# A change to a kernel

A Trainium2 kernel in raw Bass. Each change is traced through the code before it is run; then its result is given, and at the end why.

## The inputs

From the reference program:

~~~python
D_MODEL = 1024
BATCH = 1
SEQ = 128
DEPTH = 1
DEC_BATCH = 1
DEC_SEQ = 256
PAST_LEN = 128
GRID_W = 64
EPS = 1e-6
N_MOD = 6
A_HEADS = 8
A_HEAD_DIM = 64
A_V_DIM = 2 * A_HEAD_DIM
A_QK_W = A_HEADS * 2 * A_HEAD_DIM
A_V_W = A_HEADS * A_V_DIM
Q_BLOCK = 128
ROPE_BASE = 10000.0
S_INNER = 2 * D_MODEL
S_HEADDIM = 64
S_HEADS = S_INNER // S_HEADDIM
S_GROUPS = 4
S_HPG = S_HEADS // S_GROUPS
S_STATE = 128
S_CONV = 3
S_CHUNK = 128
S_CONV_CH = S_INNER + 2 * S_GROUPS * S_STATE
N_EXPERTS = 16
EC_FACTOR = 2
D_FF = 2 * D_MODEL
IN_SIZES = (A_QK_W, A_QK_W, A_V_W, S_INNER, S_CONV_CH, 2 * S_HEADS, 2 * D_MODEL)
IN_SPLIT = tuple(sum(IN_SIZES[:i + 1]) for i in range(len(IN_SIZES) - 1))
IN_WIDTH = sum(IN_SIZES)
kernel_name = 'hybrid_diffattn_ssd_ec_diffusion_step'
~~~

The reference program's inputs, by name, type and shape:

~~~text
x_prompt: float32 [1, 128, 1024]
x_sample: float32 [1, 256, 1024]
cache_k: float32 [1, 1, 128, 8, 128]
cache_v: float32 [1, 1, 128, 8, 128]
state_ssd: float32 [1, 1, 2, 32, 64, 128]
c: float32 [1, 1024]
c_ctx: float32 [1024]
w_ada: float32 [1, 1024, 6144]
b_ada: float32 [1, 6144]
g_pre_mix: float32 [1, 1024]
g_post_mix: float32 [1, 1024]
g_pre_ffn: float32 [1, 1024]
g_post_ffn: float32 [1, 1024]
w_in: float32 [1, 1024, 10304]
lam_q1: float32 [1, 64]
lam_k1: float32 [1, 64]
lam_q2: float32 [1, 64]
lam_k2: float32 [1, 64]
w_subln: float32 [1, 128]
conv_w: float32 [1, 3, 3072]
conv_b: float32 [1, 3072]
dt_bias: float32 [1, 2, 32]
a_log: float32 [1, 2, 32]
d_skip: float32 [1, 32]
w_ssd_norm: float32 [1, 2048]
w_o_attn: float32 [1, 1024, 1024]
w_o_ssd: float32 [1, 2048, 1024]
w_out: float32 [1, 1024, 1024]
w_router: float32 [1, 1024, 16]
w_gate: float32 [1, 16, 1024, 2048]
w_up: float32 [1, 16, 1024, 2048]
w_down: float32 [1, 16, 2048, 1024]
~~~

## The kernel

This version passes the check below. Parts that the changes do not touch are left out, as marked.

~~~python
import math
from contextlib import ExitStack
import numpy as np
import concourse.bass as bass
from concourse import mybir
F32 = mybir.dt.float32
U32 = mybir.dt.uint32
ALU = mybir.AluOpType
ACT = mybir.ActivationFunctionType
AX = mybir.AxisListType
P = 128
NT = 3
NTOK = NT * P
D = 1024
KT = D // P
EPS = 1e-6
CW = 512
A_HEADS, A_HD, A_VD = 8, 64, 128
S_INNER, S_HEADS, S_HD, S_GROUPS, S_STATE = 2048, 32, 64, 4, 128
S_HPG = S_HEADS // S_GROUPS
NE, CAP_P, CAP_S, D_FF = 16, 16, 32, 2048
CAP = CAP_P + CAP_S
HALF = P // 2
GE = 4
# ... lines 25 to 28 left out
PAD = NTOK + 1
TOK = (0, P + 1, 2 * P + 1)
FF_SLOTS = 6
C_ID, C_TF, C_TB, C_PM, C_ON, C_COS, C_SIN, C_IO, C_SEL, C_END = 0, 128, 256, 384, 512, 640, 896, 1152, 1154, 1156
def shape_constants():
# ... lines 34 to 38 left out
    half, nf = A_HD // 2, A_HD // 4
    for d in range(P):
        if d % half < nf:
# ... lines 42 to 48 left out
    axis = (i % A_HD) // half
# ... lines 50 to 57 left out
class Count:
    def __init__(self, eng, sem):
        self.eng, self.sem, self.n = eng, sem, 0
    def do(self, ins):
        self.n += 1
        return ins.then_inc(self.sem, 1)
    def settle(self):
        self.eng.wait_ge(self.sem, self.n)
def build(nc, t_in, t_out, consts, scratch):
    ctx = ExitStack()
    with ctx:
        arena = ctx.enter_context(nc.sbuf_tensor("arena", [P, 53184], F32))
        psum = ctx.enter_context(nc.psum_tensor("psum", [P, 8, 512], F32))
        sems = {}
        def sem(name):
            if name not in sems:
                sems[name] = ctx.enter_context(nc.semaphore(name))
            return sems[name]
        def at(kib, *shape):
            n = int(np.prod(shape))
            off = int(kib * 256)
            assert off + n <= 53184, (kib, shape)
            v = arena[:, off:off + n]
            if len(shape) == 1:
                return v
            names = "abcd"[:len(shape)]
            return v.rearrange(f"p ({' '.join(names)}) -> p {' '.join(names)}",
                               **{k: s for k, s in zip(names[1:], shape[1:])})
        slots = [at(16 * s, KT, CW) for s in range(FF_SLOTS)]
        cst = at(96, C_END)
        ident, tri_f, tri_b = cst[:, C_ID:C_ID + P], cst[:, C_TF:C_TF + P], cst[:, C_TB:C_TB + P]
        perm, ones = cst[:, C_PM:C_PM + P], cst[:, C_ON:C_ON + P]
# ... lines 90 to 104 left out
        gpost = small(2 * KT, 2)
# ... lines 106 to 110 left out
        lam_in, lam_t = at(58, 4, A_HD), small(8)
# ... lines 112 to 114 left out
        h1T = at(110, KT, NTOK)
        mergedT = at(122, KT, NTOK)
# ... lines 117 to 133 left out
        st_out = at(90.75, 2, 512)
        BC = at(134, 8, PAD)
        BTM = at(146.25, NT, 512)
        oT = at(152.25, 16, NTOK)
        csT = at(152.25, 2, NT, P)
        ebuf = at(176.25, 4, S_HPG, P)
        gsT = at(192.25, KT, NTOK)
        qT = at(134, A_HEADS, NTOK)
        kT = at(146, A_HEADS, 512)
        vT = at(162, 4, D)
        oTa = at(178, A_HEADS, NTOK)
        gaT = at(190, KT, NTOK)
        k_out = at(202, D)
        rope_raw = at(64, 2, 2 * P)
        rope_tmp = at(66, 2 * P)
        ck_raw = at(67, D)
        prob = at(71, 2, 2, NTOK)
        amix = at(77, 2, NTOK)
        aT = at(80, 2, NTOK)
        o_sb = at(83, 4, P)
        o_junk = at(85, P)
        proj_tmp = at(86, 2, NTOK)
        x = at(110, NT, D)
        hT = at(122, 16, HALF)
# ... lines 158 to 174 stand in the diff
        Gt_p, Gt_s = at(164, 4, P), at(166, 4, 2 * P)
# ... lines 176 to 181 stand in the diff
        def cols(w, c, k=0):
            return w[k * D:(k + 1) * D, c:c + CW].rearrange("(k p) n -> p k n", p=P)
        chunks = []
        def add(w, c, k=0):
            chunks.append(cols(w, c, k))
        for j in range(4):
            add(w_ada, j * CW)
        add(w_in, B0)
        add(w_in, C0)
        for g in range(S_GROUPS):
            add(w_in, X0 + g * CW)
            add(w_in, Z0 + g * CW)
        for j in range(2):
            add(w_in, GS0 + j * CW)
        for j in range(2):
            for k in range(2):
                add(t_in["w_o_ssd"][0], j * CW, k)
        for c in (Q0, K0, V0, GA0):
            for j in range(2):
                add(w_in, c + j * CW)
        for j in range(4, 12):
            add(w_ada, j * CW)
        for w in ("w_o_attn", "w_out"):
            for j in range(2):
                add(t_in[w][0], j * CW)
# ... lines 207 to 215 left out
        beside_attn = {2 + 3 * n: p for n, p in enumerate(
# ... lines 217 to 219 left out
        def _(pe):
            n_p, n_x, n_w, n_t = [0], [0], [0], [0]
            AT["chunk_end"] = []
            def p_written():
                pe.wait_ge(sem("p_free"), n_p[0])
            def x_written():
                pe.wait_ge(sem("x_free"), n_x[0])
            def p_bank(k=1):
                n = n_p[0]
                n_p[0] += k
                if n + k > 4:
                    pe.wait_ge(sem("p_free"), n + k - 4)
                return psum[:, n % 4] if k == 1 else None
            def p_done(mm):
                mm.then_inc(sem("p_ready"), 1)
            def x_bank():
                n = n_x[0]
                n_x[0] += 1
                if n >= 4:
                    pe.wait_ge(sem("x_free"), n - 3)
                return psum[:, 4 + n % 4]
            def x_done(mm):
                mm.then_inc(sem("x_ready"), 1)
# ... lines 243 to 247 left out
            def chunk_used():
                AT["chunk_end"].append(("p_ready", n_p[0]))
            def cm_tile(w, ct, src=None, last=False):
                src = h1T if src is None else src
                b = p_bank()
                for k in range(KT):
                    mm = pe.matmul(b[:, 0:NTOK], w[:, k, ct * P:(ct + 1) * P], src[:, k, :],
                                   start=k == 0, stop=k == KT - 1)
                p_done(mm)
                if last:
                    chunk_used()
            def tm_tile(w, t, src=None, last=False):
                src = h1T if src is None else src
                b = p_bank()
# ... lines 262 to 264 left out
                p_done(mm)
                if last:
                    chunk_used()
            def ada():
                w = chunk()
                b = p_bank()
# ... lines 271 to 274 left out
                p_done(mm)
                chunk_used()
                ada_at.append(n_p[0])
            def ada_cm(j):
                pe.wait_ge(sem("p_free"), ada_at[j])
                b = x_bank()
# ... lines 281 to 283 left out
                x_done(mm)
# ... lines 285 to 287 left out
            def transposes(pairs):
                b = x_bank()
                at_ = 0
                for src in pairs:
                    rows, width = src.shape[0], int(np.prod(src.shape[1:]))
                    mm = pe.transpose(b[0:width, at_:at_ + rows], src, ident[0:rows, 0:rows])
                    at_ += rows
                x_done(mm)
# ... lines 296 to 317 left out
            for ts in ((0,), (1, 2)):
                b = p_bank()
                for i, t in enumerate(ts):
# ... lines 321 to 323 left out
                p_done(mm)
            AT["dt"] = n_p[0]
# ... lines 326 to 338 left out
            b = x_bank()
# ... lines 340 to 342 left out
            x_done(mm)
            b = x_bank()
            mm = pe.matmul(b[:, 0:NT * 64], ones, tmp_a[:, :, :], start=True, stop=True)
            x_done(mm)
            for d, tri in ((0, tri_f), (1, tri_b)):
                b = x_bank()
# ... lines 349 to 351 left out
                x_done(mm)
# ... lines 353 to 375 left out
            for u, (g, t) in enumerate(units):
                if t == 0:
                    pe.wait_ge(sem("t_used"), x_items[g])
                    for tt in range(NT):
                        transposes([xs[:, c, TOK[tt]:TOK[tt] + P] for c in range(4)])
# ... lines 381 to 384 left out
                b = x_bank()
                mm = pe.matmul(b[:, 0:P], BC[:, g, TOK[t]:TOK[t] + P], BC[:, 4 + g, TOK[t]:TOK[t] + P],
                               start=True, stop=True)
                x_done(mm)
                if t == 0:
                    for d in range(2):
                        pe.wait_ge(sem("xdec_ready"), 4 * g + d + 1)
                        pe.wait_ge(sem("x_free"), btm_at)
                        b = x_bank()
# ... lines 394 to 396 left out
                        x_done(mm)
                        AT.setdefault("st", []).append(n_x[0])
                if t == 1:
                    for d in range(2):
                        pe.wait_ge(sem("xdec_ready"), 4 * g + 2 + d + 1)
                        b = x_bank()
                        mm = pe.matmul(b[:, :], BTM[:, 1 + d, g * P:(g + 1) * P], xdec[:, d, :],
                                       start=True, stop=True)
                        x_done(mm)
# ... lines 406 to 411 left out
                b = x_bank()
# ... lines 413 to 417 left out
                x_done(mm)
                if t:
                    if t == 1:
                        pe.wait_ge(sem("x_free"), hT1_at)
                    for d in range(2):
                        fresh = (t == 1) == (d == 0)
                        b = x_bank()
                        mm = pe.matmul(b[:, :], BC[:, 4 + g, TOK[t]:TOK[t] + P],
                                       h0T[:, d, :] if fresh else hT1[:, d, :], start=True, stop=True)
                        x_done(mm)
            back_to_cm(len(units) - 1)
            AT["gs"] = n_p[0]
            x_written()
            for j in range(2):
                n0 = n_p[0]
                p_bank(4)
                for k2 in range(2):
                    w = chunk()
                    for ct in range(4):
                        for k in range(KT):
                            mm = pe.matmul(psum[:, (n0 + ct) % 4, 0:NTOK], w[:, k, ct * P:(ct + 1) * P],
                                           oT[:, k2 * KT + k, :], start=k2 == 0 and k == 0,
                                           stop=k2 == 1 and k == KT - 1)
                        if k2 == 1:
                            p_done(mm)
# ... lines 443 to 447 left out
            def rope(i):
                pe.wait_ge(sem("p_free"), AT["q"] + i + 1)
                b = x_bank()
                x_done(pe.matmul(b[:, 0:2 * P], perm, rope_raw[:, i % 2, :], start=True, stop=True))
            AT["q"] = n_p[0]
# ... lines 453 to 471 left out
            AT["v"] = n_p[0]
            pairs = [(h, t) for h in range(A_HEADS) for t in range(NT)]
            NA = len(pairs)
            assert n_p[0] % 2 == 0
            AT["attn"] = n_p[0]
            pe.wait_ge(sem("rope_done"), 2 * A_HEADS)
            pe.wait_ge(sem("x_free"), AT["ck"])
            pe.wait_ge(sem("p_free"), AT["v"])
# ... lines 480 to 483 left out
            def scores(i):
                h, t = pairs[i]
                k0, kn = (0, P) if t == 0 else (P, NTOK)
                n = n_p[0]
                AT.setdefault("scores", []).append(n)
                p_bank(2)
                for m in range(2):
                    r = slice(m * A_HD, (m + 1) * A_HD)
                    mm = pe.matmul(psum[:, (n + m) % 4, 0:kn], qT[r, h, t * P:(t + 1) * P],
                                   kT[r, h, k0:k0 + kn], start=True, stop=True)
                    p_done(mm)
            late = []
            scores(0)
            for i in range(NA + 5):
# ... lines 498 to 508 left out
                        ada()
                        late.append(n)
                if 2 <= i <= NA + 1:
                    h, t = pairs[i - 2]
                    pe.wait_ge(sem("a_ready"), i - 1)
                    transposes([amix[:, i % 2, c * P:(c + 1) * P] for c, _ in key_blocks(t)])
                    aT_at.append(n_x[0])
                if 3 <= i <= NA + 2:
                    h, t = pairs[i - 3]
                    pe.wait_ge(sem("x_free"), aT_at[i - 3])
                    b = x_bank()
                    kb = key_blocks(t)
                    for c, vb in kb:
                        mm = pe.matmul(b[:, 0:P], aT[:, (i - 3) % 2, c * P:(c + 1) * P],
                                       vT[:, vb, h * P:(h + 1) * P], start=c == 0, stop=c == len(kb) - 1)
                    x_done(mm)
                if i >= 5:
                    pe.wait_ge(sem("on_ready"), i - 4)
                    transposes([o_sb[:, (i - 5) % 4, :]])
            AT["attn_end"] = n_p[0]
            AT["oTa"] = n_x[0]
            x_written()
            for _ in range(2):
                w = chunk()
                for ct in range(4):
# ... lines 534 to 548 stand in the diff
                    tm_tile(w, t, src=mergedT, last=t == 2)
            spread()
            pe.wait_ge(sem("xn2_ready"), NT)
            for k in range(KT):
                transposes([xn[:, t, k * P:(k + 1) * P] for t in range(NT)])
            x_written()
            pe.wait_ge(sem("wr_in"), 16)
            b = x_bank()
            for t in range(NT):
                for k in range(KT):
                    mm = pe.matmul(b[:, t * NE:(t + 1) * NE], h2T[:, k, t * P:(t + 1) * P], wr[:, k, :],
                                   start=k == 0, stop=k == KT - 1)
# ... lines 561 to 566 stand in the diff
                x_done(pe.matmul(b[:, 0:n], ones[0:NE, :], idx_blk[0:NE, 0:n], start=True, stop=True))
            x_written()
            for k in range(KT):
                b = x_bank()
                x_done(pe.matmul(b[:, 0:NE * CAP_P], xn[:, 0, k * P:(k + 1) * P], S_p, start=True, stop=True))
                b = x_bank()
                pe.matmul(b[:, :], xn[:, 1, k * P:(k + 1) * P], S_s[:, 0, :], start=True, stop=False)
                x_done(pe.matmul(b[:, :], xn[:, 2, k * P:(k + 1) * P], S_s[:, 1, :], start=False, stop=True))
# ... lines 575 to 581 stand in the diff
                for i in range(GE):
                    pe.wait_ge(sem("xe_ready"), g * GE + (i + 1))
# ... lines 584 to 589 stand in the diff
                    for c in range(12):
                        s = (c + 2) % FF_SLOTS
                        if c == 8:
                            h_to_cm(3)
                            pe.wait_ge(sem("hT_done"), g * 16 + (4 * i + 5))
                        pe.wait_ge(sem(f"ff_slot{s}"), g * 128 + (32 * i + 16 * (c // 6 + 1)))
                        w = slots[s]
                        if c < 8:
                            j, up = c // 2, c % 2
                            bank, src, k0 = 2 * up + j % 2, xe, 0
                            if not up:
                                pe.wait_ge(sem("h_done"), g * 16 + (4 * i + j + 1))
                        else:
                            j, up = (c - 8) // 2, c % 2
                            bank, src, k0 = 5 + j, hT, KT * up
                            if not up:
                                pe.wait_ge(sem(f"d_free{j}"), g * GE + (i + 1))
                        first, last = c < 8 or not up, c < 8 or up
                        for k in range(KT):
                            for q in range(2):
                                mm = pe.matmul(psum[HALF * q:HALF * (q + 1), bank, 0:2 * P], src[:, k0 + k, :],
                                               w[:, k, 2 * P * q:2 * P * (q + 1)], start=bool(first and k == 0),
                                               stop=bool(last and k == KT - 1), tile_position=(0, HALF * q))
                        if c < 8:
                            mm.then_inc(sem("gu_ready" if up else "ff_used"), 1)
                            if up and j:
                                h_to_cm(j - 1)
# ... lines 617 to 632 stand in the diff
            for n, src in enumerate(chunks):
                if n >= 2:
                    name, value = AT["chunk_end"][n - 2]
                    sp.wait_ge(sem(name), value)
                sp.dma_start(slots[n % 2], src).then_inc(sem(f"w_in_slot{n % 2}"), 16)
            wg, wu, wd = t_in["w_gate"][0], t_in["w_up"][0], t_in["w_down"][0]
            def expert_chunk(e, c):
                w, c0, k0 = ((wg, wu)[c % 2], c // 2, 0) if c < 8 else (wd, (c - 8) // 2, c % 2)
                return w[e, k0 * D:(k0 + 1) * D, c0 * CW:(c0 + 1) * CW].rearrange("(k p) n -> p k n", p=P)
            def load(e, c):
                s = (c + 2) % FF_SLOTS
                sp.dma_start(slots[s], expert_chunk(e, c)).then_inc(sem(f"ff_slot{s}"), 16)
            def wait_used(e, c):
                if c >= 8 and c % 2:
                    sp.wait_ge(sem(f"d_ready{(c - 8) // 2}"), e + 1)
                elif c % 2:
                    sp.wait_ge(sem("gu_ready"), e * 4 + (c // 2 + 1))
                else:
                    sp.wait_ge(sem("ff_used"), e * 6 + (c // 2 + 1))
            for c in range(12):
                if c == 0:
                    sp.wait_ge(sem("ssd_over"), 1)
                if c == 2:
                    sp.wait_ge(sem("attn_over"), 1)
# ... lines 657 to 661 left out
            with sp.Fori(1, NE) as e:
# ... lines 663 to 667 left out
        def _(pool):
# ... lines 669 to 671 left out
            for i, name in enumerate(("lam_q1", "lam_k1", "lam_q2", "lam_k2")):
# ... lines 673 to 679 left out
            def store(dst, src, waits):
                pool.wait_ge(sem(waits[0]), waits[1])
                n_store[0] += 1
                pool.dma_start(dst, src).then_inc(sem("stored"), 16)
            for t in range(NT):
                power(stat[:, t:t + 1], stat[:, 4 + t:5 + t], ("ms_ready", t + 1))
            pool.wait_ge(sem("x_free"), AT["csT"])
# ... lines 687 to 708 left out
            for u, (g, t) in enumerate(units):
# ... lines 710 to 729 left out
            store(t_out["v"][0, 0].rearrange("s h d -> s (h d)"), vT[:, 0, :], ("p_free", AT["v"]))
# ... lines 731 to 747 left out
        def _(act):
            n_p, n_t, n_c = [0], [0], [0]
            use_of_conv = []
            def p_take():
                n = n_p[0]
                n_p[0] += 1
                act.wait_ge(sem("p_ready"), n + 1)
                return psum[:, n % 4]
            def p_free(ins):
                return ins.then_inc(sem("p_free"), 1)
# ... lines 758 to 761 left out
            def rows(dst, at_, src, n, s):
                act.dma_start(dst[at_:at_ + n, :], src.rearrange("(a p) -> a p", p=P)).then_inc(sem(s), 16)
# ... lines 764 to 766 left out
            for i, name in enumerate(("g_pre_mix", "g_post_mix", "g_pre_ffn", "g_post_ffn")):
# ... lines 768 to 774 left out
            act.wait_ge(sem("x_free"), 1)
            act.activation(junk1[:, 0:16], vec_a[:, 80:96], ACT.Tanh, scale=0.5).then_inc(sem("cond_t"), 1)
# ... lines 777 to 781 left out
            def ada(j):
                b = p_take()
                if j >= 2:
                    act.wait_ge(sem("x_ready"), AT["ada_x"][j - 2])
                p_free(act.activation(mod_rows[:, j % 2, :], b[:, :], ACT.Copy))
            for j in range(4):
                ada(j)
            def conv_in(i, ch):
                b = p_take()
# ... lines 791 to 793 left out
                act.activation(r[:, 1:P + 1], b[:, 0:P], ACT.Copy)
                p_free(act.activation(r[:, P + 2:PAD + 1], b[:, P:NTOK], ACT.Copy))
                act.wait_ge(sem("p_free"), n_p[0])
                act.activation(cc, r[:, 1:PAD + 1], ACT.Identity, scale=vec_b[:, 24 + ch:25 + ch],
# ... lines 798 to 803 left out
            def z_in(g, t):
                b = p_take()
                p_free(act.activation(zs2[:, g % 2, t, :], b[:, :], ACT.Copy, scale=0.5))
                return n_p[0]
            def z_tanh(g, t, n):
                act.wait_ge(sem("p_free"), n)
                t_write()
                act.activation(th, zs2[:, g % 2, t, :], ACT.Tanh).then_inc(sem("t_ready"), 1)
            def items(todo):
                prev = None
                for it in [*todo, None]:
# ... lines 815 to 821 left out
                    elif it:
                        b = p_take()
                        p_free(act.activation(gsT[:, it[1], :], b[:, 0:NTOK], ACT.Tanh, scale=0.5))
# ... lines 825 to 831 left out
            act.wait_ge(sem("x_free"), 2)
            items([("x", 4 + j, c_) for j in range(2) for c_ in range(4)])
            act.wait_ge(sem("dtp_in"), 48)
            for lo, n in ((0, 1), (1, 2)):
                b = p_take()
                p_free(act.activation(dt[:, lo:lo + n, :], b[:, 0:64 * n].rearrange("p (t h) -> p t h", h=64), ACT.Copy))
# ... lines 838 to 848 left out
            act.activation(lam_t[:, 2:4], lam_t[:, 0:2], ACT.Exp).then_inc(sem("lam_exp"), 1)
            for u, (g, t) in enumerate(units):
# ... lines 851 to 858 left out
            for i in range(KT):
                b = p_take()
# ... lines 861 to 864 left out
                p_free(act.activation(proj_tmp[:, i % 2, :], b[:, 0:NTOK], ACT.Copy, scale=0.5))
            for i in range(2 * A_HEADS):
                b = p_take()
# ... lines 868 to 872 left out
                dst = qT[:, h, 0:P] if i < A_HEADS else kT[:, h, 0:P]
                act.activation(dst, b[:, 0:P], ACT.Copy)
                p_free(act.activation(rope_raw[:, i % 2, :], b[:, P:NTOK], ACT.Copy))
            for j in range(2):
                for t in range(NT):
                    b = p_take()
                    vb = 0 if t == 0 else t + 1
                    p_free(act.activation(vT[:, vb, j * CW:(j + 1) * CW], b[:, :], ACT.Copy))
            def exps(i):
                kn = P if i % NT == 0 else NTOK
# ... lines 883 to 885 left out
                for m in range(2):
                    b = p_take()
                    p_free(act.activation(prob[:, i % 2, m, 0:kn], b[:, 0:kn], ACT.Exp, scale=A_HD ** -0.5,
                                          bias=neg_max[:, i % 2, m:m + 1], accum_out=row_sum[:, i % 2, m:m + 1]))
            exps(0)
            for i in range(A_HEADS * NT):
                if i + 1 < A_HEADS * NT:
                    exps(i + 1)
                for kind, n in beside_attn.get(i, []):
                    if kind == "ga":
                        b = p_take()
                        p_free(act.activation(gaT[:, n, :], b[:, 0:NTOK], ACT.Tanh, scale=0.5))
                    else:
                        ada(n)
            for i in range(KT):
                b = p_take()
                if i >= 2:
                    act.wait_ge(sem("merged_ready"), KT + i - 1)
                p_free(act.activation(proj_tmp[:, i % 2, :], b[:, 0:NTOK], ACT.Copy, scale=0.5))
            act.wait_ge(sem("x_free"), AT["oTa"])
            for j in range(2):
                for t in range(NT):
                    b = p_take()
                    p_free(act.activation(y[:, t, j * CW:(j + 1) * CW], b[:, :], ACT.Copy))
            act.wait_ge(sem("p_free"), n_p[0])
            act.wait_ge(sem("attn_over"), 1)
            for t in range(NT):
                act.activation(xn[:, t, :], y[:, t, :], ACT.Square, accum_out=stat[:, 32 + t:33 + t]).then_inc(sem("sq_ready"), 1)
            for t in range(NT):
                act.wait_ge(sem("xnew_ready"), t + 1)
# ... lines 916 to 921 stand in the diff
                for i in range(GE):
                    for j in range(4):
                        act.wait_ge(sem("gu_ready"), g * 16 + (4 * i + j + 1))
                        act.wait_ge(sem("h_done"), g * 16 + (4 * i + j + 1))
# ... lines 926 to 942 stand in the diff
                               accum_out=stat[:, 32 + t:33 + t]).then_inc(sem("sq_ready"), 1)
        @block.vector
        def _(dve):
            c = Count(dve, sem("dve_step"))
            n_x, n_t, n_c = [0], [0], [0]
            z_at = {}
            def x_take():
                n = n_x[0]
                n_x[0] += 1
                dve.wait_ge(sem("x_ready"), n + 1)
                return psum[:, 4 + n % 4]
            def x_free(ins):
                return ins.then_inc(sem("x_free"), 1)
            def link(ins):
                c.do(ins)
                c.settle()
            def x_settle():
                dve.wait_ge(sem("x_free"), n_x[0])
            def wide(v, n):
                return v.unsqueeze(2).broadcast_to([v.shape[0], v.shape[1], n])
            b = x_take()
            x_free(dve.tensor_copy(vec_a, b[:, 0:96]))
            b = x_take()
            dve.tensor_scalar(vec_b[:, 0:96], b[:, 0:96], 0.5, None, ALU.mult)
# ... lines 967 to 989 left out
            dve.tensor_reduce(lam_t[:, 0:2], lam_in[:, 0:4:2, :], AX.X, ALU.add).then_inc(sem("lam_dot"), 1)
# ... lines 991 to 994 left out
            def affine(dst, sc, sh, gain):
                dve.scalar_tensor_tensor(dst[:, 0:KT, :], mod[:, sc:sc + KT, :], 1.0, wide(vec_a[:, gain:gain + KT], 2),
                                         ALU.add, ALU.mult)
                link(dve.tensor_copy(dst[:, KT:2 * KT, :], mod[:, sh:sh + KT, :]))
# ... lines 999 to 1002 left out
            dve.memset(lam_t[:, 7:8], 0.0)
            def to_cm(dst, aff):
                for k in range(KT):
                    b = x_take()
                    dve.tensor_scalar(dst[:, k, 0:P], b[:, 0:P], aff[:, k, 0:1], aff[:, KT + k, 0:1], ALU.mult, ALU.add)
                    x_free(dve.tensor_scalar(dst[:, k, P:NTOK], b[:, P:NTOK], aff[:, k, 1:2], aff[:, KT + k, 1:2],
# ... lines 1009 to 1020 left out
            def conv_out(i, dst):
                dve.wait_ge(sem("t_ready"), n_t[0] + 1)
                n_t[0] += 1
                dve.scalar_tensor_tensor(dst, th[:, 0:PAD], 1.0, conv2[:, i % 2], ALU.add, ALU.mult)\
# ... lines 1025 to 1046 left out
            dve.wait_ge(sem("p_free"), AT["dt"])
# ... lines 1048 to 1076 left out
            for d in range(2):
                b = x_take()
                x_free(dve.tensor_copy(csT[0:32, d], b[0:32, 0:NTOK].rearrange("p (t l) -> p t l", l=P)))
# ... lines 1080 to 1084 left out
            link(dve.tensor_tensor(lam_t[:, 4:5], lam_t[:, 3:4], lam_t[:, 2:3], ALU.subtract))
            link(dve.tensor_scalar(lam_t[:, 4:5], lam_t[:, 4:5], LAM_INIT, None, ALU.subtract))
# ... lines 1087 to 1108 left out
            for u, (g, t) in enumerate(units):
# ... lines 1110 to 1112 left out
                if t == 0:
                    for tt in range(NT):
                        b = x_take()
                        x_free(dve.tensor_copy(xTM[:, tt, :], b[:, :]))
# ... lines 1117 to 1121 left out
                for d, tri in ((0, tri_f), (1, tri_b)):
                    last = dve.tensor_tensor(cbm[:, u % 2, d, :], b[:, 0:P], tri, ALU.mult)
# ... lines 1124 to 1140 left out
                for d in range(2):
                    n = 2 * u + d
                    dve.wait_ge(sem("e_ready"), n + 1)
                    for h in range(S_HPG):
                        e_ = ebuf[:, n % 4, h, :]
                        last = dve.scalar_tensor_tensor(e_, e_, dt[:, t, 32 * d + 8 * g + h:32 * d + 8 * g + h + 1],
# ... lines 1147 to 1154 left out
                if t == 1:
                    for d in range(2):
                        b = x_take()
                        tt = 1 + d
                        link(dve.tensor_tensor(hT1[:, d].rearrange("p (h e) -> p h e", e=S_HD),
                                               h0T[:, d].rearrange("p (h e) -> p h e", e=S_HD),
                                               wide(e_tot[:, tt, 32 * d + 8 * g:32 * d + 8 * g + 8], S_HD), ALU.mult))
# ... lines 1162 to 1185 left out
            dve.wait_ge(sem("p_free"), AT["gs"])
            x_settle()
            dve.memset(lam_t[:, 6:7], 0.0).then_inc(sem("ssd_over"), 1)
            for i in range(KT):
                dve.wait_ge(sem("p_free"), AT["gs"] + i + 1)
                dve.scalar_tensor_tensor(mergedT[:, i, :], gsT[:, i, :], 1.0, proj_tmp[:, i % 2, :],
                                         ALU.add, ALU.mult).then_inc(sem("merged_ready"), 1)
            for i in range(2 * A_HEADS):
                h = i % A_HEADS
                b = x_take()
                dst = qT[:, h, P:NTOK] if i < A_HEADS else kT[:, h, 2 * P:4 * P]
                c.do(dve.tensor_tensor(dst, rope_raw[:, i % 2, :], cos_t, ALU.mult))
# ... lines 1198 to 1200 left out
                dve.tensor_tensor(dst, dst, rope_tmp, ALU.add).then_inc(sem("rope_done"), 1)
# ... lines 1202 to 1209 left out
            keys = lambda i: P if i % NT == 0 else NTOK
            late = []
            for i in range(NA + 5):
                if i < NA:
# ... lines 1214 to 1216 left out
                    link(dve.tensor_reduce(row_max[:, i % 2, :], psum[:, b0:b0 + 2, 0:keys(i)], AX.X, ALU.max))
# ... lines 1218 to 1225 left out
                if 1 <= i <= NA:
                    j = i - 1
                    n = keys(j)
                    dve.wait_ge(sem("p_free"), AT["scores"][j] + 2)
                    link(dve.reciprocal(inv_sum[:, j % 2, :], row_sum[:, j % 2, :]))
                    c.do(dve.tensor_tensor(inv_sum[:, j % 2, 1:2], inv_sum[:, j % 2, 1:2], lam_t[:, 4:5], ALU.mult))
# ... lines 1232 to 1238 left out
                    j = i - 2
                    b = x_take()
                    x_free(dve.tensor_copy(aT[:, j % 2, 0:keys(j)], b[:, 0:keys(j)]))
                if 3 <= i <= NA + 2:
                    j = i - 3
                    b = x_take()
                    x_free(dve.tensor_copy(o_sb[:, j % 4, :], b[:, 0:P]))
                    x_settle()
                    if j:
                        dve.wait_ge(sem("oms_ready"), j)
                    dve.tensor_tensor_reduce(out=o_junk, in0=o_sb[:, j % 4, :], in1=o_sb[:, j % 4, :],
                                             scale=1.0 / A_VD, scalar=EPS, op0=ALU.mult, op1=ALU.add,
                                             accum_out=stat[:, 16 + j % 4:17 + j % 4]).then_inc(sem("oms_ready"), 1)
                if i >= 5:
                    j = i - 5
                    h, t = divmod(j, NT)
                    b = x_take()
                    x_free(dve.tensor_scalar(oTa[:, h, t * P:(t + 1) * P], b[:, 0:P], vec_b[:, 112:113], None, ALU.mult))
            x_settle()
            affine(aff2, 32, 24, 64)
            dve.tensor_tensor(gpost[:, 0:KT, :], mod[:, 16:24, :], wide(vec_a[:, 56:64], 2), ALU.mult)
            link(dve.tensor_tensor(gpost[:, KT:2 * KT, :], mod[:, 40:48, :], wide(vec_a[:, 72:80], 2), ALU.mult))
            for i in range(KT):
                dve.wait_ge(sem("p_free"), AT["attn_end"] + i + 1)
# ... lines 1263 to 1280 stand in the diff
                    dve.wait_ge(sem("sq_ready"), sq + t + 1)
                    dve.tensor_scalar(stat[:, m + t:m + t + 1], stat[:, 32 + t:33 + t], 1.0 / D, EPS, ALU.mult, ALU.add)\
                       .then_inc(sem(signal), 1)
                for t in range(NT):
                    dve.wait_ge(sem("pow_done"), pw[0] + t + 1)
                    link(dve.scalar_tensor_tensor(y[:, t, :], y[:, t, :], stat[:, r + t:r + t + 1],
                                                  Gb[:, min(t, 1), :], ALU.mult, ALU.mult))
                    dve.tensor_tensor(x[:, t, :], x[:, t, :], y[:, t, :], ALU.add).then_inc(sem(done), 1)
                pw[0] += NT
            dve.wait_ge(sem("x_again"), 32)
            residual(24, 20, "ms2_ready", "xnew_ready", 3)
            dve.wait_ge(sem("xnew_ready"), NT)
            normalise(lambda t: xn[:, t, :], lambda t: x[:, t, :], 4, 0, "ms3_ready", "xn2_ready", 6)
            to_cm(h2T, aff2)
            b = x_take()
            x_free(dve.tensor_copy(lg, b[:, 0:NT * NE].rearrange("p (t e) -> p t e", e=NE)))
            x_settle()
            link(dve.tensor_reduce(route[:, 0:NT], lg, AX.X, ALU.max))
            dve.tensor_tensor(lg, lg, wide(route[:, 0:NT], NE), ALU.subtract).then_inc(sem("lgm_ready"), 1)
            dve.wait_ge(sem("lge_ready"), 1)
            link(dve.tensor_reduce(route[:, 0:NT], lg, AX.X, ALU.add))
            link(dve.reciprocal(route[:, 0:NT], route[:, 0:NT]))
            dve.tensor_tensor(affin, lg, wide(route[:, 0:NT], NE), ALU.mult).then_inc(sem("affin_ready"), 1)
            b = x_take()
            x_free(dve.tensor_copy(affT[0:NE, :], b[0:NE, 0:NTOK]))
            x_settle()
            for lo, n, cap, o in ((0, P, CAP_P, 0), (P, 2 * P, CAP_S, CAP_P)):
                for r in range(cap // 8):
                    a_ = affT[0:NE, lo:lo + n]
                    m8 = mx8[0:NE, o + 8 * r:o + 8 * r + 8]
                    link(dve.max(m8, a_))
                    c.do(dve.max_index(idx_u[0:NE, o + 8 * r:o + 8 * r + 8], m8, a_))
# ... lines 1313 to 1318 stand in the diff
                if i:
                    dve.wait_ge(sem("x_ready"), n_x[0])
                dve.tensor_tensor(idx_blk[0:NE, 0:n].rearrange("p (e c) -> p e c", c=cap), iv,
# ... lines 1322 to 1338 stand in the diff
            for j in range(4):
# ... lines 1340 to 1357 stand in the diff
                    dve.tensor_copy(hT[:, 4 * j:4 * j + 4, :].rearrange("p (q a) s -> p a q s", a=2),
                                    psum[:, 4, 0:2 * P].rearrange("p (a q s) -> p a q s", a=2, q=2)).then_inc(sem("hT_done"), 1)
                for i in range(GE):
                    dve.tensor_copy(xe[:, :, 0:CAP], xeT[:, :, bass.ds(g * GE + i, 1), :].rearrange("p a b c -> p a (b c)"))\
                       .then_inc(sem("xe_ready"), 1)
                    for j in range(4):
                        dve.wait_ge(sem("sg_ready"), g * 16 + (4 * i + j + 1))
                        dve.tensor_tensor(h_sb[:, j % 2, :], sg[:, j % 2, :], psum[:, 2 + j % 2, 0:2 * P], ALU.mult)\
                           .then_inc(sem("h_done"), 1)
# ... lines 1367 to 1378 stand in the diff
    import numpy as _np
    import concourse.bacc as _bacc
    from concourse import mybir as _mybir
    from concourse.bass_utils import run_bass_kernel_spmd as _run
    names = ["x_prompt", "x_sample", "cache_k", "cache_v", "state_ssd", "c", "c_ctx", "w_ada", "b_ada",
             "g_pre_mix", "g_post_mix", "g_pre_ffn", "g_post_ffn", "w_in", "lam_q1", "lam_k1", "lam_q2", "lam_k2",
             "w_subln", "conv_w", "conv_b", "dt_bias", "a_log", "d_skip", "w_ssd_norm", "w_o_attn", "w_o_ssd",
             "w_out", "w_router", "w_gate", "w_up", "w_down"]
    nc = _bacc.Bacc("TRN2", target_bir_lowering=False, num_devices=1)
    arrays, t_in, t_out = {}, {}, {}
    f32 = _mybir.dt.float32
    for name in names:
        a = _np.ascontiguousarray(inputs[name])
        arrays["in_" + name] = a
        t_in[name] = nc.dram_tensor("in_" + name, a.shape, f32, kind="ExternalInput").ap()
    arrays["shape_consts"] = shape_constants()
    consts = nc.dram_tensor("shape_consts", (P, C_END), f32, kind="ExternalInput").ap()
    outs = {"xp": (1, P, D), "xs": (1, 2 * P, D), "k": (1, 1, P, A_HEADS, 2 * A_HD),
            "v": (1, 1, P, A_HEADS, A_VD), "state": (1, 1, 2, S_HEADS, S_HD, S_STATE)}
    for name, shape in outs.items():
        t_out[name] = nc.dram_tensor("out_" + name, shape, f32, kind="ExternalOutput").ap()
    scratch = nc.dram_tensor("cs_rows", (2, NT, S_HEADS, P), f32, kind="Internal").ap()
    build(nc, t_in, t_out, consts, scratch)
    r = _run(nc, [arrays], core_ids=[0])
    return tuple(r.results[0]["out_" + name] for name in outs)
~~~

## The check

Each version is built for the chip and then run in the instruction-level simulator with its race detector on. The run must end, and the outputs must be finite and agree with the reference within bounds. A version can fail by a data race, a semaphore race, a deadlock, NaN or inf, wrong values, a read of memory that it has not written, or a refusal by the build. The simulator fills memory that was never written with NaN and refuses most reads of bytes that still belong to an earlier tile.

## Change 1, to the kernel above

~~~diff
--- before.py
+++ after.py
@@ -158,17 +158,17 @@
         xe = at(126, KT, HALF)
         wr = at(128, KT, NE)
         lg, affin = at(128.5, NT, NE), at(128.75, NT, NE)
-        affT, work = at(129, NTOK), at(130.5, NTOK)
+        affT = at(129, NTOK)
         idx_u, idx_f = at(132, CAP).bitcast(U32), at(132.25, CAP)
         mx8 = at(132.5, CAP)
         y = at(134, NT, D)
         S_p, S_s = at(134, NE * CAP_P), at(135, 2, NE * CAP_S)
-        SG_p, SG_s = at(139, NE * CAP_P), at(140, 2, NE * CAP_S)
-        idx_blk = at(144, NE * CAP_S)
+        SG_s = at(139, 2, NE * CAP_S)
+        SG_p = at(143, NE, CAP_S)
         xn = at(146, NT, D)
         h2T = at(158, KT, NTOK)
+        idx_blk = at(158, NE * CAP_S)
         stage_s, stage_p = at(146, D), at(150, D)
-        y_sb = at(154, 2, 2 * P)
         h_sb = at(156, 2, 2 * P)
         sg = at(158, 2, 2 * P)
         Gs_cur, Gp_cur = at(160, 2 * P), at(161, P)
@@ -176,6 +176,7 @@
         xeT = at(170, KT, NE, CAP)
         Gb = at(199, 2, D)
         diag = at(93.5, 4, P)
+        diag2 = at(194.5, 2, 4, P)
         mod_rows = at(89.25, 2, CW)
         last_junk = at(32, D)
         w_in, w_ada = t_in["w_in"][0], t_in["w_ada"][0]
@@ -534,15 +535,12 @@
                     cm_tile(w, ct, src=oTa, last=ct == 3)
             pe.wait_ge(sem("merged_ready"), 2 * KT)
             def spread():
-                for c in range(2):
-                    for j in range(2):
-                        b = x_bank()
-                        for q in range(4):
-                            spread.n += 1
-                            pe.wait_ge(sem("diag_ready"), spread.n)
-                            mm = pe.matmul(b[:, q * P:(q + 1) * P], ones, diag[:, q, :], start=True, stop=True)
-                        x_done(mm)
-            spread.n = 0
+                for n in range(4):
+                    b = x_bank()
+                    for q in range(4):
+                        pe.wait_ge(sem("diag_ready"), 4 * n + q + 1)
+                        mm = pe.matmul(b[:, q * P:(q + 1) * P], ones, diag[:, q, :], start=True, stop=True)
+                    x_done(mm)
             for _ in range(2):
                 w = chunk()
                 for t in range(NT):
@@ -561,6 +559,12 @@
             x_done(mm)
             pe.wait_ge(sem("affin_ready"), 1)
             transposes([affin[:, t, :] for t in range(NT)])
+            for n in range(4):
+                pe.wait_ge(sem("diag2_ready"), 4 * (n + 1))
+                b = p_bank()
+                for q in range(4):
+                    mm = pe.matmul(b[:, q * P:(q + 1) * P], ones, diag2[:, n % 2, q, :], start=True, stop=True)
+                p_done(mm)
             for i, n in ((0, NE * CAP_P), (1, NE * CAP_S)):
                 pe.wait_ge(sem("idx_ready"), i + 1)
                 b = x_bank()
@@ -575,7 +579,7 @@
             pe.wait_ge(sem("SG_ready"), NT)
             for j in range(4):
                 transposes([SG_s[:, t, j * P:(j + 1) * P] for t in range(2)])
-            transposes([SG_p[:, j * HALF:(j + 1) * HALF] for j in range(4)])
+            transposes([SG_p[:, GE * j:GE * (j + 1), :].rearrange("p e c -> p (e c)") for j in range(NE // GE)])
             x_written()
             p_written()
             with pe.Fori(0, NE // GE) as g:
@@ -584,6 +588,8 @@
                     def h_to_cm(j):
                         pe.wait_ge(sem("h_done"), g * 16 + (4 * i + j + 3))
                         pe.wait_ge(sem("hT_done"), g * 16 + (4 * i + j + 1))
+                        if i == 0 and j == 0:
+                            pe.wait_ge(sem("comb_done"), g * 6 + 2)
                         for a in range(2):
                             mm = pe.transpose(psum[:, 4, a * P:(a + 1) * P], h_sb[:, j % 2, a * P:(a + 1) * P], ident)
                         mm.then_inc(sem("hT_psum"), 1)
@@ -617,16 +623,18 @@
                         else:
                             mm.then_inc(sem(f"d_ready{j}" if up else "ff_used"), 1)
                 pe.wait_ge(sem("Gcur_ready"), g + 1)
-                pe.wait_ge(sem("staged"), g * (16 * 4 * GE) + 16 * 4 * GE)
-                for n, (t, half) in enumerate([(t, half) for t in (1, 2, 0) for half in range(2)]):
+                for j in range(2):
+                    pe.wait_ge(sem(f"d_free{j}"), g * GE + (GE + 1))
+                pe.wait_ge(sem("hT_done"), g * 16 + 17)
+                for n, (t, half) in enumerate([(t, half) for t in range(NT) for half in range(2)]):
                     pe.wait_ge(sem("comb_done"), g * 6 + (n + 1))
+                    bank = (7, 4)[n % 2]
                     cols_ = slice(half * CW, (half + 1) * CW)
                     if t:
-                        mm = pe.matmul(psum[:, 7, :], Gs_cur[:, (t - 1) * P:t * P], stage_s[:, cols_], start=True, stop=True)
+                        mm = pe.matmul(psum[:, bank, :], Gs_cur[:, (t - 1) * P:t * P], stage_s[:, cols_], start=True, stop=True)
                     else:
-                        mm = pe.matmul(psum[:, 7, :], Gp_cur[0:HALF, :], stage_p[0:HALF, cols_], start=True, stop=True)
+                        mm = pe.matmul(psum[:, bank, :], Gp_cur, stage_p[:, cols_], start=True, stop=True)
                     mm.then_inc(sem("comb_ready"), 1)
-            spread()
         @block.sync
         def _(sp):
             sp.dma_start(cst, consts).then_inc(sem("const_in"), 16)
@@ -916,6 +924,19 @@
                 act.activation(xn[:, t, :], x[:, t, :], ACT.Square, accum_out=stat[:, 32 + t:33 + t]).then_inc(sem("sq_ready"), 1)
             act.wait_ge(sem("lgm_ready"), 1)
             act.activation(lg, lg, ACT.Exp).then_inc(sem("lge_ready"), 1)
+            def diagonals(n):
+                cnd, j = n // 2, n % 2
+                for q in range(4):
+                    act.activation(diag2[:, n % 2, q, :], ident, ACT.Copy,
+                                   scale=gpost[:, KT + 4 * j + q, cnd:cnd + 1]).then_inc(sem("diag2_ready"), 1)
+            diagonals(0)
+            diagonals(1)
+            n0 = n_p[0]
+            for n in range(4):
+                b = p_take()
+                p_free(act.activation(Gb[:, n // 2, (n % 2) * CW:(n % 2 + 1) * CW], b[:, :], ACT.Copy))
+                if n < 2:
+                    diagonals(n + 2)
             for j in range(2):
                 act.activation(route[:, 4 + j:5 + j], stat[:, 32 + j:33 + j], ACT.Copy).then_inc(sem(f"d_free{j}"), 1)
             with act.Fori(0, NE // GE) as g:
@@ -926,17 +947,14 @@
                         act.activation(sg[:, j % 2, :], psum[:, j % 2, 0:2 * P], ACT.Silu).then_inc(sem("sg_ready"), 1)
                     for j in range(2):
                         act.wait_ge(sem(f"d_ready{j}"), g * GE + (i + 1))
-                        if i and not j:
-                            act.wait_ge(sem("staged"), g * (64 * GE) + 64 * i)
-                        act.activation(y_sb[:, j, :], psum[:, 5 + j, 0:2 * P], ACT.Copy).then_inc(sem(f"d_free{j}"), 1)
-                    for j in range(2):
-                        act.wait_ge(sem(f"d_free{j}"), g * GE + (i + 2))
-                    for q in range(2):
-                        for dst, at_, n, lo in ((stage_p, CAP_P * i, CAP_P, 0), (stage_s, CAP_S * i, CAP_S, CAP_P)):
-                            act.dma_start(dst[at_:at_ + n, :].rearrange("s (c q n) -> s c q n", c=2, q=2)[:, :, q, :],
-                                          y_sb[HALF * q + lo:HALF * q + lo + n, :, :]).then_inc(sem("staged"), 16)
-            act.wait_ge(sem("comb_done"), 1 + 6 * (NE // GE))
+                        for q in range(2):
+                            c0 = j * CW + q * 2 * P
+                            for dst, lo in ((stage_s, 0), (stage_p, CAP_S)):
+                                cp = act.activation(dst[CAP_S * i:CAP_S * (i + 1), c0:c0 + 2 * P],
+                                                    psum[HALF * q + lo:HALF * q + lo + CAP_S, 5 + j, 0:2 * P], ACT.Copy)
+                        cp.then_inc(sem(f"d_free{j}"), 1)
             for t in range(NT):
+                act.wait_ge(sem("comb_done"), 6 * (NE // GE) - 2 + 2 * (t + 1))
                 if t:
                     act.wait_ge(sem("sq_ready"), 9 + t)
                 act.activation(last_junk, y[:, t, :], ACT.Square,
@@ -1263,18 +1281,18 @@
                 tv = proj_tmp[:, i % 2, :]
                 link(dve.scalar_tensor_tensor(tv, gaT[:, i, :], 1.0, tv, ALU.add, ALU.mult))
                 dve.tensor_tensor(mergedT[:, i, :], mergedT[:, i, :], tv, ALU.add).then_inc(sem("merged_ready"), 1)
-            def spread(first):
+            def spread():
                 for cnd in range(2):
                     for j in range(2):
                         for q in range(4):
-                            dve.tensor_scalar(diag[:, q, :], ident, gpost[:, first + 4 * j + q, cnd:cnd + 1], None, ALU.mult)\
+                            dve.tensor_scalar(diag[:, q, :], ident, gpost[:, 4 * j + q, cnd:cnd + 1], None, ALU.mult)\
                                .then_inc(sem("diag_ready"), 1)
                         b = x_take()
                         x_free(dve.tensor_copy(Gb[:, cnd, j * 512:(j + 1) * 512], b[:, :]))
                 x_settle()
             dve.wait_ge(sem("merged_ready"), 2 * KT)
             dve.wait_ge(sem("stored"), 32 * S_GROUPS + 32)
-            spread(0)
+            spread()
             dve.memset(lam_t[:, 6:7], 0.0).then_inc(sem("attn_over"), 1)
             def residual(m, r, signal, done, sq):
                 for t in range(NT):
@@ -1313,6 +1331,7 @@
                     c.settle()
                     link(dve.match_replace(a_, m8, a_, -1.0))
                 link(dve.tensor_copy(idx_f[0:NE, o:o + cap], idx_u[0:NE, o:o + cap]))
+            c.do(dve.memset(SG_p[:, :, CAP_P:CAP_S], 0.0))
             for i, (cap, o) in enumerate(((CAP_P, 0), (CAP_S, CAP_P))):
                 n = NE * cap
                 iv = idx_f[0:NE, o:o + cap].unsqueeze(1).broadcast_to([NE, NE, cap])
@@ -1322,17 +1341,18 @@
                                   wide(ident[0:NE, 0:NE], cap), ALU.mult).then_inc(sem("idx_ready"), 1)
                 b = x_take()
                 for tt in range(1 + i):
-                    dst, dg = (S_s[:, tt, :], SG_s[:, tt, :]) if i else (S_p, SG_p)
+                    dst = S_s[:, tt, :] if i else S_p
+                    dg = SG_s[:, tt, :].rearrange("p (e c) -> p e c", c=cap) if i else SG_p[:, :, 0:cap]
                     last = dve.tensor_scalar(dst, b[:, 0:n], iota[:, tt:tt + 1], None, ALU.is_equal)
                     if tt == i:
                         x_free(last)
                         x_settle()
                     else:
                         link(last)
-                    dve.tensor_tensor(dg.rearrange("p (e c) -> p e c", c=cap), dst.rearrange("p (e c) -> p e c", c=cap),
+                    dve.tensor_tensor(dg, dst.rearrange("p (e c) -> p e c", c=cap),
                                       wide(affin[:, i + tt, :], cap), ALU.mult).then_inc(sem("SG_ready"), 1)
             for k in range(KT):
-                for cnd, (cap, o) in enumerate(((CAP_P, 0), (CAP_S, CAP_P))):
+                for cnd, (cap, o) in enumerate(((CAP_P, CAP_S), (CAP_S, 0))):
                     b = x_take()
                     x_free(dve.tensor_scalar(xeT[:, k, :, o:o + cap], b[:, 0:NE * cap].rearrange("p (e c) -> p e c", c=cap),
                                              aff2[:, k, cnd:cnd + 1], aff2[:, KT + k, cnd:cnd + 1], ALU.mult, ALU.add))
@@ -1340,18 +1360,19 @@
                 b = x_take()
                 x_free(dve.tensor_copy(Gt_s[:, j, :], b[:, 0:2 * P]))
             b = x_take()
-            x_free(dve.tensor_copy(Gt_p[0:HALF], b[0:HALF, :].rearrange("p (j t) -> p j t", t=P)))
+            x_free(dve.tensor_copy(Gt_p, b[:, :].rearrange("p (j t) -> p j t", t=P)))
             x_settle()
             c.do(dve.memset(xe[:, :, CAP:HALF], 0.0))
             dve.memset(y, 0.0).then_inc(sem("comb_done"), 1)
+            dve.memset(lam_t[:, 4:5], 0.0).then_inc(sem("comb_done"), 1)
             dve.memset(lam_t[:, 5:6], 0.0).then_inc(sem("h_done"), 1)
             dve.memset(lam_t[:, 6:7], 0.0).then_inc(sem("h_done"), 1)
             dve.memset(lam_t[:, 7:8], 0.0).then_inc(sem("hT_done"), 1)
-            dve.wait_ge(sem("comb_done"), 1)
+            dve.wait_ge(sem("comb_done"), 2)
             c.settle()
             with dve.Fori(0, NE // GE) as g:
                 dve.tensor_copy(Gs_cur, Gt_s[:, bass.ds(g, 1), :].rearrange("p a t -> p (a t)"))
-                dve.tensor_copy(Gp_cur[0:HALF], Gt_p[0:HALF, bass.ds(g, 1), :].rearrange("p a t -> p (a t)"))\
+                dve.tensor_copy(Gp_cur, Gt_p[:, bass.ds(g, 1), :].rearrange("p a t -> p (a t)"))\
                    .then_inc(sem("Gcur_ready"), 1)
                 def hidden_to_cm(i, j):
                     dve.wait_ge(sem("hT_psum"), g * 16 + (4 * i + j + 1))
@@ -1367,12 +1388,11 @@
                         if j:
                             hidden_to_cm(i, j - 1)
                     hidden_to_cm(i, 3)
-                for n, (t, half) in enumerate([(t, half) for t in (1, 2, 0) for half in range(2)]):
+                for n, (t, half) in enumerate([(t, half) for t in range(NT) for half in range(2)]):
                     dve.wait_ge(sem("comb_ready"), g * 6 + (n + 1))
                     acc = y[:, t, half * CW:(half + 1) * CW]
-                    dve.tensor_tensor(acc, acc, psum[:, 7, :], ALU.add).then_inc(sem("comb_done"), 1)
-            dve.wait_ge(sem("comb_done"), 1 + 6 * (NE // GE))
-            spread(KT)
+                    dve.tensor_tensor(acc, acc, psum[:, (7, 4)[n % 2], :], ALU.add).then_inc(sem("comb_done"), 1)
+            dve.wait_ge(sem("comb_done"), 2 + 6 * (NE // GE))
             residual(24, 20, "ms4_ready", "out_ready", 9)
     return nc
 def kernel(**inputs):
~~~

### Trace

1. The diff, hunk by hunk.
 - Layout: `work` and `y_sb` go. `SG_s` is at 139 to 143 KiB, `SG_p` at 143 to 145 as [16, 32], `idx_blk` at 158 to 160, and new `diag2` at 194.5 to 198.5.
 - PE: `spread` runs once; a second set of diagonal matmuls goes through p banks with `diag2_ready`; `SG_p` is transposed in four 128-wide blocks; `h_to_cm` gains a `comb_done` wait; the combine alternates banks 7 and 4 in order t = 0, 1, 2 and waits on `d_free`, `hT_done` instead of `staged`.
 - ACT: builds `diag2`, writes `Gb`, copies PSUM banks 5 and 6 straight to `stage_s`/`stage_p`, and waits on `comb_done` per t at the end.
 - DVE: `SG_p` padding memset, swapped `xeT` slots, full-height `Gt_p` and `Gp_cur`, a second initial `comb_done` increment, combine in the new order.

2. Space. Does `diag2` meet a live neighbour? `xeT` is 8·16·48 = 6144 floats, 24 KiB, 170 to 194; `Gb` starts at 199. `gaT` (190 to 202) was last read by DVE in the merge, before `lgm_ready`, on which ACT waits. No live overlap.

3. `idx_blk` at 158 overlaps `h2T` and `sg`. DVE writes it after taking the logits bank, whose `x_done` follows the last `h2T` matmul. ACT writes `sg` after `gu_ready`, which PE raises later than the index matmuls, and the PSUM page's account has matmuls completing in program order. Both sides close.

4. `diag2` handshake. ACT writes buffers 0 and 1 (8 increments). PE waits for 4, 8, 12, 16. At n = 0 ACT's `p_take()` waits for `p_ready` of the group that read buffer 0, and only then `diagonals(2)` rewrites it; n = 1 does the same for buffer 1. `gpost` was linked on DVE long before `lgm_ready`. The `Copy` with a [P,1] `scale` is an ordinary pointer scale for ACTIVATE. PE adds four p groups and ACT takes four, so the counts stay equal.

5. `Gb`: ACT overwrites it while the first residual might still read? Those reads are linked on DVE before `lgm_ready`. The final readers: PE's `p_written()` waits for every `p_free`, then PE leads to `comb_ready`, on which DVE waits. Ordered both ways.

6. `SG_p` padding. The memset covers columns 16 to 32 of each expert; the tensor_tensor writes 0 to 16. The memset's `dve_step` is settled by `link(last)` at i = 1, tt = 0, before the third `SG_ready`, on which PE waits. Four blocks of [P, 128] transpose into 512 columns, one bank; `Gt_p` takes all 128 rows. Every byte has a writer.

7. Slots. `xeT` sample slots are 0 to 32, prompt 32 to 48, and `xe` 48 to 64 is zeroed and settled. So PSUM rows `HALF*q + 0..32` are sample and `32..64` prompt plus zeros. Start partitions are 0, 32, 64, 96; `stage` rows 32i match `Gt` rows 32·e + c within a group of four experts. The padding rows carry 0 times 0, hence finite.

8. Staging order. The last of four ACT copies per j increments `d_free{j}`; ACT is strict FIFO. `d_free` starts at 1 and gains 4 per trip; PE waits `g*GE + (GE + 1)`: 5, 9, 13, 17, all reached. ACT rewrites `stage` in trip g+1 only after `d_ready`, which PE issues after the combine matmuls of trip g. The removed `staged` waits have no remaining waiter in the printed lines.

9. Bank 4 shared by hidden transposes and combine. `hT_done` starts at 1 and gains 16 per trip, so `g*16 + 17` is 17 at g = 0 and 65 at g = 3: all copies of bank 4 are finished. On the way back, `h_to_cm` at i = j = 0 waits `g*6 + 2`. `comb_done` starts at 2 and gains 6 per trip, so at g = 1 this is 8 = 2 + 6, meaning all adds of trip 0. Closed.

10. Combine waits `g*6 + (n + 1)`. At g = 0: n = 0 needs 1, n = 1 needs 2, both given by the two memsets. n = 2 (bank 7 again) needs 3, the add of n = 0. n = 3 needs 4, the add of n = 1. At g = 1, n = 0 needs 7 = 2 + 5, the add of n = 4 in bank 7. At g = 3, n = 5 needs 24 = 20 + 4, the add of n = 3 in bank 4. Two banks in flight, each drained before reuse.

11. End of the kernel. How high does `comb_done` go? The increments are `dve.memset(y, 0.0).then_inc(sem("comb_done"), 1)`, the new `dve.memset(lam_t[:, 4:5], 0.0).then_inc(sem("comb_done"), 1)`, and six adds per trip for `NE // GE` = 16 // 4 = 4 trips. Total 2 + 24 = 26. DVE's own closing wait, `2 + 6 * (NE // GE)` = 26, agrees with that.

12. ACT's new wait is `act.wait_ge(sem("comb_done"), 6 * (NE // GE) - 2 + 2 * (t + 1))`. The base is 24 − 2 = 22.
 - t = 0: 24.
 - t = 1: 26.
 - t = 2: 28.
 
 Against the last trip (g = 3, start 20): rows of t = 0 are complete at 22, t = 1 at 24, t = 2 at 26. The wait runs two too high for each t. For t = 0 and 1 that is only late; for t = 2 it asks for 28, and 26 is the maximum.

13. Could anything else raise `comb_done`? After the loop DVE only runs `residual(24, 20, "ms4_ready", "out_ready", 9)`, whose printed increments go to `ms4_ready`, `out_ready` and, through `link`, `dve_step`. PE and ACT increment no `comb_done` in the printed lines. Some Pool lines are left out, but the old waits `g*6 + (n+1)` with a start of 1 were exact, and an extra increment inside the loop would have broken that count. Nothing supplies two more.

14. The consequence. ACT squares t = 0 and t = 1, raising `sq_ready` to 11, then stops at the wait for 28. DVE's residual at t = 2 waits for `sq_ready` ≥ `sq + t + 1` = 12, which the third Square alone would give. So DVE stops, `out_ready` does not complete, and the last sample rows are not finished. No branch avoids it.

15. Weighing. Steps 2 to 10 left no race, unwritten read or illegal operand standing; slot arithmetic and values hold up. The unreachable threshold of step 12 depends on no timing and is met on every schedule. The forecast is a hang at the last activation, with `comb_done` at 26 against a wait for 28.

Verdict before the run: it deadlocks (chance of passing: 3 in 100).

### Result

The version deadlocked.

~~~text
DeadlockException: Deadlock detected!
simulate(): machine quiescent with 13 timeline(s) still parked — deadlock:
  The program has branches, so an instruction said to be still to come may never run.
  Core 0: ACT is stuck at I-4698 (EventSemaphore, just before kernel.py:960): comb_done (Sem142) is 26 and must be >= 28. Everything found on this core that adds to it has run; DVE I-6983 (TensorTensor, kernel.py:1394) is the last in program order.
  Core 0: PL is stuck at I-3778 (TensorTensor, kernel.py:687): ms4_ready (Sem171) is 2 and must be >= 3. DVE I-6992 (TensorScalarPtr, kernel.py:1300) would add 1, but DVE is stuck at it.
  Core 0: DVE is stuck at I-6992 (Tens
~~~

## Trying a fix

Step 12 found this fault: the message has ACT at `comb_done` 26 needing 28, its wait for t = 2. PL's `ms4_ready`, 2 against 3, follows; DVE's entry is cut. A repair needs thresholds 22, 24, 26 there; the other printed `comb_done` waits already fit.

~~~diff
--- before.py
+++ after.py
@@ -955,5 +955,5 @@
                         cp.then_inc(sem(f"d_free{j}"), 1)
             for t in range(NT):
-                act.wait_ge(sem("comb_done"), 6 * (NE // GE) - 2 + 2 * (t + 1))
+                act.wait_ge(sem("comb_done"), 6 * (NE // GE) - 2 + 2 * t)
                 if t:
                     act.wait_ge(sem("sq_ready"), 9 + t)
~~~

The waits become 22, 24 and 26, the counts at which both halves of y for t = 0, 1 and 2 are summed in the last trip, so all three are reached. The new risk is that Square on one t now runs beside the adds of the next; their bytes of y differ and DVE raises every count. What remains is a wrong value that the hang hid, which the slot arithmetic makes unlikely. Chance of passing: 90 in 100.

The patched version passed the check.

The pass confirms that 22, 24 and 26 are reachable and late enough for correct results in the simulator; the patched version was not run on a chip. The patch cures the fault and gives up nothing: the wait per t stays, so the Square of one t may overlap the adds of the next. A repair did not need exactly these thresholds: a single wait for 26 would also end this hang, and 22, 24 and 26 are the lowest counts at which t = 0, 1 and 2 are complete. The hunks of change 1 passed together, and none was tested alone.

## Why change 1 failed

The rule is the code's own: a `wait_ge` passes only if the increments of its semaphore can reach the value. Before the change one initial increment and 24 adds made 25, exactly what the one closing ACT wait, `1 + 6 * (NE // GE)`, asked for.

A chip run would hang too (not run): the Trainium skill's page "Debugging Trainium Hangs" names an unsatisfiable semaphore wait as a usual cause.

The trace in hindsight. Step 12 decided it, on the total formed in step 11. Step 14's chain holds: DVE stops in the first loop of `residual`, before the loop that raises `out_ready`, so no row of `x` gets its last addition, the last sample rows among them. Step 13 leaned partly on left-out Pool lines and an argument from the older waits; the message settles it, because everything found that adds to `comb_done` had run. The race and slot closures of steps 2 to 10 are supported in the simulator by the pass of the patched version.

To carry over. When a change alters the increments of a semaphore or the thresholds of its waits, total for each wait the increments that can run without it, and compare the largest value of its threshold with that total.
